# A change to a kernel

A Trainium2 kernel in raw Bass. Each change is traced through the code before it is run; then its result is given, and at the end why.

## The inputs

From the reference program:

~~~python
D_MODEL = 2048
BATCH = 1
SEQ = 256
DEPTH = 1
N_MIXERS = 2
N_HEADS = 16
HEAD_DIM = 128
N_KV_GROUPS = 4
HEADS_PER_GROUP = N_HEADS // N_KV_GROUPS
CMP_BLOCK = 32
CMP_STRIDE = 16
CMP_HIDDEN = 2 * HEAD_DIM
SEL_BLOCK = 64
SEL_TOPK = 16
WINDOW = 512
Q_BLOCK = 128
N_GATES = 3
KV_WIDTH = N_KV_GROUPS * HEAD_DIM
NSA_IN_COLS = N_HEADS * HEAD_DIM + 6 * KV_WIDTH + N_GATES * N_HEADS
REL_BUCKETS = 32
REL_MAX_DIST = 128
SSM_GROUP = 16
SSM_GROUPS = D_MODEL // SSM_GROUP
SSM_STATE = 64
D_FF = ((8 * D_MODEL + 2) // 3 + 255) // 256 * 256
N_NSA_LAYERS = (DEPTH + N_MIXERS - 1) // N_MIXERS
N_S5_LAYERS = DEPTH // N_MIXERS
RMS_EPS = 1e-6
NEG_INF = -1e30
FORCE_SCORE = 1e9
MIX_WIDTH = D_MODEL
BLOCK = 128
EPS = 1e-6
SWA_HEADS = 16
SWA_KV_HEADS = 2
SWA_HEAD_DIM = 64
SWA_GROUP = SWA_HEADS // SWA_KV_HEADS
WINDOW_2 = 128
MLA_HEADS = 8
MLA_Q_RANK = 384
MLA_KV_RANK = 128
MLA_NOPE_DIM = 128
MLA_ROPE_DIM = 64
MLA_V_DIM = 128
MLA_QK_DIM = MLA_NOPE_DIM + MLA_ROPE_DIM
def setup_inputs(seed=0):
    out = dict(first_inputs(seed))
    for name, value in second_inputs(seed + 1).items():
        if name != "x":
            out[name + "_2"] = value
    return out
def setup_inputs(seed=0):
    import zlib
    import numpy as np
    out = dict(_drawn_inputs(seed))
    spreads = {}
    factors = {'mix_norm_g': 7.388,
     'ffn_norm_g': 4.024,
     'final_norm_g': 2.806,
     'cmp_pos_k': 8.0,
     'b_mod_2': 3.729,
     'attn_norm_g_2': 8.0,
     'swa_sinks_2': 45.867,
     'rel_bias_2': 3.033,
     'mla_q_norm_g_2': 8.0,
     'mla_kv_norm_g_2': 8.0,
     'mlp_norm_g_2': 6.159,
     'final_norm_g_2': 7.775}
    for name, (base, spread) in spreads.items():
        noise = np.random.default_rng([zlib.crc32(name.encode()), seed]).standard_normal(out[name].shape)
        drawn = base * np.exp(spread * noise) if base else spread * noise
        out[name] = __import__('jax').numpy.asarray(drawn.astype(out[name].dtype))
    for name, factor in factors.items():
        out[name] = (out[name] * factor).astype(out[name].dtype)
    return out
~~~

## The kernel

This version passes the check below. Parts that the changes do not touch are left out, as marked.

~~~python
import math
from collections import deque
import numpy as np
import concourse.bass as bass
from concourse import mybir
F32 = mybir.dt.float32
F32R = mybir.dt.float32r
ALU = mybir.AluOpType
ACT = mybir.ActivationFunctionType
AX_X = mybir.AxisListType.X
S = 256
D = 2048
KT = D // 128
FF1 = 5632
FF2 = 8192
NEG = -1e30
EPS = 1e-6
NRAW = 4
KB = 1024
BASE = 16 * KB + 128
IN_NAMES = [
    "x", "rel_bias", "mix_norm_g", "ffn_norm_g", "final_norm_g", "nsa_w_in", "nsa_w_out",
# ... lines 23 to 32 left out
    def onehot(dist, far):
        t = np.zeros((33, len(dist)), np.float32)
        for i, d in enumerate(dist):
            if 0 <= d < far:
                t[bucket[d], i] = 1.0
            else:
                t[32, i] = 1.0
        return t
# ... lines 41 to 54 left out
WIDE = [("w", 0, 0, 0, 2 * S), ("w", 128, 1, 0, 2 * S)]
TOK512 = [("t0", 0, 0, 0, 512), ("t1", 0, 1, 0, 512)]
CMP = [("c", 0, 0, 0, 256)]
class Plan:
    def __init__(self):
        self.slabs, self.chunks, self.parts, self.order = [], [], [], []
        self.loads = []
        self.bank_turn = {}
        self.bank_count = {b: 0 for b in range(4, 8)}
    def slab(self, kind, arg, w, row0, kts, c0, ncol, groups, x, per=None, base=0, cols=None):
        per = per or max(1, min(8, 2048 // ncol))
        s = dict(tail={("down1z", 12): 1, ("out2", 12): 1, ("down2z", 12): 2}.get((kind, arg), 0), i=len(self.slabs), kind=kind, arg=arg, w=w, row0=row0, kts=kts, c0=c0, nc=ncol,
                 groups=groups, x=x, base=base, cols=cols or slice(c0, c0 + ncol), reg=len(self.slabs) % 2)
        s["list"] = [(s, k, min(per, kts - k), k + per >= kts) for k in range(0, kts, per)]
        self.slabs.append(s)
        return s
    def queue(self, *together):
        for i in range(max(len(s["list"]) for s in together)):
            for s in together:
                if i < len(s["list"]):
                    n = len(self.chunks)
                    _, _, nk, last = s["list"][i]
                    self.chunks.append(s["list"][i])
                    h = nk if nk == 4 and s["groups"] is WIDE else (nk + 1) // 2
                    for a, z in ((0, h), (h, nk)):
                        if z > a:
                            self.parts.append((n, a, z))
                    s["end"] = len(self.parts)
    def chain(self, chunks):
        for c in chunks:
            n = len(self.chunks)
            self.chunks.append(c)
            h = c[2] // 2
            whole = c[2] == 4 and (c[1] > 4 or c[1] == 4 and c[0]["arg"] == 1)
            self.parts += [(n, 0, 4)] if whole else [(n, 0, h), (n, h, c[2])]
    def mix(self, some, others):
        pairs = zip([c for s in some for c in s["list"]], [c for s in others for c in s["list"]])
        self.chain([c for pair in pairs for c in pair])
    def uses(self, unit, *banks):
        for b in banks:
            self.bank_turn[unit, b] = self.bank_count[b]
            self.bank_count[b] += 1
    def put(self, *unit):
        self.order.append(unit)
XTILES = [(0, 2), (2, 4), (4, 8), (8, 12), (12, 16)]
XSPLIT = {(0, 2): 2, (1, 2): 3, (0, 4): 4}
XLOAD = {0: [0], 1: [1], 3: [2], 5: [3], 6: [4]}
STEP_FIRST = (86, 110, 418)
BANKS_OF = {"toep": (5, 7), "gates": (5,), "kcc": (4,), "vcc": (5,), "cscore": (6,), "cturn": (6,), "cmpturn": (4,),
            "scores": (4, 5), "turn": (6,), "values": (7,), "vrows": (5,), "xturn": (4, 5), "rowcast": (6,)}
def make_plan():
    P = Plan()
    slab, queue, put = P.slab, P.queue, P.put
# ... lines 108 to 130 left out
    nsa_end = len(P.parts)
    def down(kind, w, row0, kts, x, pair=False):
        new = [slab(kind, 4 * i, w, row0, kts, 512 * i, 512, TOK512, x) for i in range(4)]
        if pair:
            queue(new[0], new[1])
        else:
            queue(new[0])
            queue(new[1])
        queue(new[2])
        queue(new[3])
        return new
# ... lines 142 to 159 left out
    W = "w_in_2"
# ... lines 161 to 170 left out
    def uq_columns(j):
        nope = [192 * h + c for h in (2 * j, 2 * j + 1) for c in range(128)]
        rope = [192 * h + 128 + c for h in (2 * j, 2 * j + 1) for c in range(64)]
        return nope + rope
    uq = [slab("uq", j, "w_uq_2", 0, 3, 0, 384,
               [("f", 0, 0, 0, S), ("f", 128, 0, 256, S), ("f", 256, 1, 0, S)], "cq", per=3,
               cols=uq_columns(j))
          for j in range(4)]
# ... lines 179 to 183 left out
    out2 = down("out2", "w_out_2", 0, KT, "h5", True)
# ... lines 185 to 223 left out
    side, later, every = deque(), [], []
    st = dict(split=0, cursor=0, rate=1, due=0.0, parts=0, held=[], kept=0, owing=0, gemv=0.0, credit=0.0)
# ... lines 226 to 233 left out
    def unit(*u):
        P.uses(u, *BANKS_OF.get(u[0], ()))
        if u[0] == "latent":
            P.uses(("sum", 3), 6)
        put(*u)
        if u[0] == "xturn" and u[1] == "h3":
            have["h3"] = u[2] + 4
        if u[0] == "rowcast":
            have["row"] = u[1]
            put("rowkeep", u[1])
        if u == ("rowcast", 0):
            have["rstd"] = True
            while unscaled:
                put("feat", unscaled.pop(0))
    def load(what, i):
        P.loads.append((what, i))
        put("load", len(P.loads) - 1)
        return len(P.loads) - 1
# ... lines 252 to 265 left out
    def step():
        u, done = side.popleft(), len(P.order)
        if u is None:
            return False
        if callable(u):
            u()
        else:
            unit(*u)
        return len(P.order) > done
    def flush_later():
        todo = later[:]
        later.clear()
        for u in todo:
            unit(*u)
    def tick():
        st["due"] += st["rate"]
        while st["due"] >= 1:
            st["due"] -= 1
            if side and step() and st["owing"]:
                st["owing"] = 2
        if st["owing"] == 2:
            st["owing"] = 0
            split()
    def drain():
        while side:
            step()
# ... lines 292 to 309 left out
    def make_u(x, m):
        assert have[x] == m
        put("usplit", x, m)
        have[x] = m + 2
    def make_norm(x):
        put("prod", x, normed[x])
        products.append((x, normed[x]))
        normed[x] += 1
    def parts_of_products(name):
        for p in products:
            put(name, *p)
        if name == "low":
            products.clear()
    def hook(s, kx, f, *a):
        hooks.setdefault((s["i"], kx), []).append((f, a))
    def x_ready(s, k):
# ... lines 326 to 336 left out
        elif x in ("h2", "h3", "h5", "u4", "u6"):
            while have[x] <= k:
                step()
    def row_half(s, h):
        put("half", s["i"], h)
        if s["kind"] == "down1z":
            put("gainhalf", s["arg"], h)
        else:
            put("sqhalf", 2 if s["kind"] == "out2" else 3, s["arg"], h)
    def finish_by_halves(s):
# ... lines 347 to 374 left out
        split()
    def late_norm(x, last, one, two, three, four=None):
        r = 2 if x == "h4" else 3
        for m in range(0, 12, 2):
# ... lines 379 to 401 left out
    def make_first(x):
        put("prod", x, 0)
        make_u("u" + x[1], 12)
        make_u("u" + x[1], 14)
        products.append((x, 0))
        normed[x] = 1
    def keep():
        st["kept"] += 1
# ... lines 410 to 449 left out
    def split_or_step():
        if st["split"] in step_first:
            step_first.discard(st["split"])
            st["owing"] = 1
        else:
            split()
    def run_chunk():
# ... lines 457 to 460 left out
        s, k, nk, last = P.chunks[n]
# ... lines 462 to 478 left out
        for kk in range(nk):
# ... lines 480 to 490 left out
            if kk == z - 1 and kk < nk - 1:
                split_or_step()
            if kk < nk - 1 and (s["groups"] is not WIDE or kk % 2) and s["groups"] is not CMP:
                tick()
        flush_later()
        if last:
            finish_slab(s)
        if st["kept"] == 1:
            st["kept"] = 2
        else:
            for _ in range(2 if st["kept"] == 2 else 1):
                split_or_step()
            st["kept"] = 0
        if last and s["kind"] in ("glu", "relu") and "late" not in s:
            put("hid", s["i"])
        tick()
# ... lines 507 to 515 left out
    def run(*ss):
        for _ in range(sum(len(s["list"]) for s in ss)):
            run_chunk()
    for i in range(2):
        put("h1", i)
        split()
        split()
    every.extend([None] * 8)
    every.append(lambda: side.extend([None] * 4 + [("rowsq",), ("stat", 0)] + [None] * 4 + [("rowcast", 0), ("makez", 0), ("toep",), None, None, ("zsplit", 0)]))
    every.extend([None] * 2)
    every.append(None)
    every.append(None)
    every.append(lambda: put("table_out", 0, st["cursor"]))
    every.append(lambda: put("makez", 1))
    every.extend([None] * 2)
    every.append(lambda: put("zsplit", 1))
    every.extend([None, None, lambda: put("cols")] + [None] * 8)
    every.extend(lambda i=i: put("table_in", i, st["cursor"]) for i in range(4))
    every.extend([None] * 6)
    every.append(lambda: put("table_out", 1, st["cursor"]))
    run(*nsa["kc"], *nsa["vc"])
    drain()
# ... lines 538 to 540 left out
    run(nsa["vs"], nsa["gl"], nsa["vw"])
    side.extend([("kcc",), ("vcc",), *[u for g in range(4) for u in (("vput", g), None)]])
    st["gemv"] = 0.75
    run(*nsa["q"][0:2])
    drain()
    got = {"h2": [], "h5": []}
    P.split_no, P.put_no = {}, {}
    hl_end = {"h2": nsa_end, "h5": in2_end}
    def hl_free(x, k):
        return hl_end[x] - (3 - k // 4 if x == "h2" else 0)
    P.hl_free = hl_free
    def flush(x):
        while got[x] and st["parts"] >= hl_free(x, got[x][0]):
            ks = [got[x].pop(0)]
            while got[x] and len(ks) < 4 and got[x][0] // 4 == ks[0] // 4:
                ks.append(got[x].pop(0))
            for k in ks:
                P.split_no[x, k] = st["splits"] + 1
            st["splits"] += 1
            if x == "h2":
                P.h2_splits = st["splits"]
            put("hsplit", x, ks[0], len(ks))
            have[x] = ks[-1] + 1
    st["splits"] = st["puts"] = 0
    flushing.append("h2")
    def tiles(x, k):
        return [k] if x == "h2" or k < 8 else [2 * k - 8, 2 * k - 7]
    def attention(at, lo, n, last, x):
        for i in range(lo, n + 3 if last else n):
            if i >= 1:
                def s0(i=i):
                    if i - 1 < n and at + i > 1:
                        put("soft3", at + i - 1)
                    if i >= 2 and i - 2 < n:
                        unit("turn", at + i - 2, 0)
                side.append(s0)
            def s1(i=i):
                if i < n:
                    unit("scores", at + i)
                    put("soft1", at + i)
            side.append(s1)
            def s2(i=i):
                if 0 <= i - 2 < n:
                    unit("turn", at + i - 2, 1)
                if i < n:
                    put("soft2", at + i)
                    if at + i == 0:
                        put("soft3", 0)
            side.append(s2)
            if i >= 3:
                def s3(i=i):
                    unit("values", at + i - 3)
                    put("out", at + i - 3)
                    k = i - 3
                    if at + k == 27:
                        put("warm", 1)
                    own = tiles(x, k)
                    if st["parts"] >= hl_free(x, own[0]) and (x == "h2" or k >= 8):
                        flush(x)
                        st["puts"] += 1
                        P.put_no[at + k] = st["puts"]
                        have[x] = own[-1] + 1
                    else:
                        got[x] += own
                side.append(s3)
    st["rate"], st["gemv"] = 1.3, 0.0
    for g in range(4):
        side.extend([None, None, ("cscore", g), None, None, None, ("cturn", g)])
        attention(0, 4 * g, 4 * g + 4, g == 3, "h2")
        if g < 3:
            run(*nsa["q"][2 * g + 2:2 * g + 4])
    st["rate"] = 1.6
    st["gemv"] = 0.0
    run(out1[0])
    for _ in range(2):
        run_chunk()
        next_gemv()
    run_chunk()
    run_chunk()
    st["credit"] = 0.0
    flushing.remove("h2")
    st["rate"] = 1.3
    st["gemv"] = 0.75
    run(out1[2], out1[3])
    late_norm("h4", ffn1[1][1][3], sl_qa[0], sl_qa[1], sl_ka, sl_qa[2:4])
    late_norm("h6", out2[3], *ffn2[0][0][0:4])
    for up, dn in ffn1:
        st["gemv"] = 0.74
        run(*up)
        st["gemv"] = 0.92
        side.extend([None] * 8 + [("warm", 0)])
        run(*dn)
    st["gemv"] = 0.0
    assert not gemvs
    put("atload")
    st["rate"] = 1
    run(*sl_qa[0:2])
    put("qrzero")
    run(sl_ka)
    st["rate"] = 0.8
    attention(16, 0, 8, False, "h5")
    run(*sl_qa[2:4])
    run(sl_cq)
    run(sl_ckv)
    flush("h5")
    later.append(("latent",))
    hook(uq[2], 1, put, "swap", 0)
    hook(uq[3], 1, put, "rope", 0)
    hook(ukv[0], 0, put, "swap", 1)
    hook(out2[0], 1, put, "rope", 1)
    run(*uq)
    drain()
    run(*ukv)
    st["rate"] = 1.5
    attention(16, 8, 12, True, "h5")
    run(out2[0], out2[1])
    run(out2[2], out2[3])
    for up, dn in ffn2:
        run(*up)
        run(*dn)
    assert st["cursor"] == len(P.chunks) and not side and not later and not hooks
    return P
class Waits:
    def __init__(self, e):
        self.e, self.seen = e, {}
    def wait_ge(self, sem, v):
        if v > self.seen.get(sem.num, 0):
            self.seen[sem.num] = v
            self.e.wait_ge(sem, v)
def build(nc, A, out):
    P = make_plan()
    ORDER, SLABS, CHUNKS, PARTS = P.order, P.slabs, P.chunks, P.parts
    part_end = {}
    for u, (n, a, z) in enumerate(PARTS):
        part_end[n] = u + 1
    slab_end = {}
    for n, (s, k, nk, last) in enumerate(CHUNKS):
        slab_end[s["i"]] = part_end[n]
    at = [BASE]
    def sem(name):
        return nc.alloc_semaphore(name)
    def sb(name, shape, dt=F32, offset=None):
        size = int(np.prod(shape[1:])) * 4
        if offset is None:
            offset = at[0]
            at[0] += (size + 31) // 32 * 32
        return nc.alloc_sbuf_tensor_at("m_" + name, shape, dt, offset=offset)
    ident = sb("ident", [128, 128])
# ... lines 689 to 696 left out
    std = sb("std", [128, S])
    w2_at = at[0]
    w2 = sb("w2", [128, 2, 2, 128])
    hidT = sb("hidT", [128, 2, 2, 60])
    kccT = sb("kccT", [128, 60])
    epsc = sb("epsc", [128, 1])
    eps2c = sb("eps2c", [128, 1])
# ... lines 704 to 707 left out
    SK = sb("SK", [128, 8, 4])
# ... lines 709 to 719 left out
    spare = sb("spare", [128, 1])
    R16b_at = at[0]
    R16b = sb("R16b", [16, 384])
    at[0] = (at[0] + 63) // 64 * 64
    big_at = at[0]
    xT = sb("xT", [128, KT, S])
    X = sb("X", [128, 2, D], offset=big_at)
    HL = sb("HL", [128, KT, 2, S], F32R)
    HI, LO = HL[:, :, 0, :], HL[:, :, 1, :]
    RAW = [sb(f"RAW{i}", [128, 2048]) for i in range(NRAW)]
    WHI = [sb(f"WHI{i}", [128, 1024], F32R) for i in range(4)]
    WLO = [sb(f"WLO{i}", [128, 1024], F32R) for i in range(4)]
    acc_at = at[0]
    CROW = sb("CROW", [128, D])
    U = at[0]
    assert U + 76 * KB <= 229344, (U, 229344 - U)
    def un(name, shape, kb, dt=F32):
        return sb(name, shape, dt, offset=U + int(kb * KB))
    OH = un("OH", [33, 768], 16)
    R16a = un("R16a", [16, 384], 24)
    qT = un("qT", [128, 16, S], 0)
# ... lines 741 to 752 left out
    Z = un("Z", [128, 32, 60], 68)
    ZR = [un(f"ZR{i}", [128, 256], 60 + 4 * i) for i in range(2)]
    ZHL = [un(f"ZHL{i}", [128, 32, 2, 60], 32 * i, F32R) for i in range(2)]
# ... lines 756 to 758 left out
    HIDH = un("HIDH", [128, 24, S], 0, F32R)
    HIDL = un("HIDL", [128, 24, S], 24, F32R)
    H3 = un("H3", [128, KT, 2, S], 0, F32R)
    H3H, H3L = H3[:, :, 0, :], H3[:, :, 1, :]
    HXH = un("HXH", [128, 8, S], 32, F32R)
    HXL = un("HXL", [128, 8, S], 40, F32R)
    SA = [un(f"SA{i}", [128, 4, S], 48 + 4 * i) for i in range(2)]
    HT = [un(f"HT{i}", [128, 4, S], 56 + 4 * i) for i in range(2)]
    JUNKX = un("JUNKX", [128, D], 48)
    GROW = un("GROW", [128, D], 64)
    JUNK = un("JUNK", [128, 512], 72)
    GATED = un("GATED", [128, 2, 512], 72)
    XG = un("XG", [128, 2, D], 0)
    XGT = un("XGT", [128, KT, S], 16)
# ... lines 773 to 775 left out
    CQH = un("CQH", [128, 4, S], 16, F32R)
    CQL = un("CQL", [128, 4, S], 20, F32R)
# ... lines 778 to 781 left out
    qsw = sb("qsw", [128, 4, S], offset=acc_at + 2 * KB)
# ... lines 783 to 787 left out
    CSQ = sb("CSQ", [128, 4, S], offset=big_at + 8 * KB)
    qnT = sb("qnT", [128, 8, S], offset=big_at)
    qrT = un("qrT", [128, 4, S], 56)
    KR = un("KR", [128, S], 60)
    knT = un("knT", [128, 8, S], 32)
    vb = un("vb", [128, 2, 1024], 40)
    YROW = un("YROW", [128, 2, D], 48)
# ... lines 795 to 797 left out
    region = [nc.alloc_psum_tensor(f"region{i}", [128, 2, 512], F32) for i in range(2)]
    bank = {i: nc.alloc_psum_tensor(f"bank{i}", [128, 512], F32) for i in range(4, 8)}
    ss = bank[6][:, 0:S]
    shift_rows = [nc.dram_tensor(n, [D], F32, kind="Internal").ap() for n in ("shift_in2", "shift_up2")]
    gate_rows = [nc.dram_tensor(n, [D], F32, kind="Internal").ap() for n in ("gate_out2", "gate_down2")]
    toep = [nc.dram_tensor(n, [16, 384], F32, kind="Internal").ap() for n in ("toepA", "toepB")]
# ... lines 804 to 809 left out
    l_swap, v_sin = [sem("l_swap0"), sem("l_swap1")], sem("v_sin")
# ... lines 811 to 817 left out
    a_u, v_u, a_qfix, v_qfix, a_ufix, v_ufix, v_shift = [sem(n) for n in ("a_u", "v_u", "a_qfix", "v_qfix", "a_ufix", "v_ufix", "v_shift")]
# ... lines 819 to 841 left out
    def halves(s):
        return [region[s["reg"]][:, b, :] for b in range(2)]
    def left(s):
        return region[s["reg"]][:, :, 0:S]
    def right(s):
        return region[s["reg"]][:, :, S:2 * S]
    def stacked(u, n):
        return WHI[u % 4][:, 0:96 * n].rearrange("p (k a n) -> p k a n", k=n, a=2)
    def by_token(t, n):
        a = t[:, :]
        return bass.AP(tensor=a.tensor, offset=a.offset, ap=[list(a.ap[0]), [0, n], [1, S]])
    def spread(a, n):
        return bass.AP(tensor=a.tensor, offset=a.offset, ap=[list(d) for d in a.ap] + [[0, n]])
    def from_right(a, first, n, jump=1):
        return bass.AP(tensor=a.tensor, offset=a.offset + first, ap=[list(d) for d in a.ap[:-1]] + [[-jump, n]])
    def block_sums(half):
        return bank[4][:, 256:496].rearrange("p (m h c) -> p m h c", m=2, h=2)[:, :, half, :]
    def two(b):
        return b[:, :].rearrange("p (m s) -> p m s", m=2)
    def name_slab(kind, arg=0):
        return next(s for s in SLABS if s["kind"] == kind and s["arg"] == arg)
    def freed(kind, arg=0):
        s = name_slab(kind, arg)
        return free_sem[s["free"][0]], s["free"][1]
    def ready(kind, arg=0):
        s = name_slab(kind, arg)
        return v_feat, s["feat"]
    def turn_no(unit, b):
        return P.bank_turn[unit, b]
    def filled(unit, b):
        return P.bank_turn[unit, b] + 1
    def head_tile(i):
        return ("h2", i) if i < 16 else ("h5", i - 16 if i < 24 else 2 * (i - 24) + 8)
    def unit_of(x, k):
        return k if x == "h2" else 16 + k if k < 8 else 24 + (k - 8) // 2
    def turned(i, br):
        return 2 * i + br + 1
    def tensor_program(e):
# ... lines 880 to 887 left out
        def bank_empty(unit, b):
            w.wait_ge(b_out[b], turn_no(unit, b))
        def tile_of(s, kx):
# ... lines 891 to 924 left out
            else:
                m = kx if x == "cq" else 3
                if x == "cq":
                    w.wait_ge(*freed("cq"))
                else:
                    w.wait_ge(v_latlo, 1)
# ... lines 931 to 1013 left out
        def scores(i):
# ... lines 1015 to 1021 left out
            elif i < 24:
# ... lines 1023 to 1025 left out
                else:
                    w.wait_ge(*freed("qa", h // 2))
                w.wait_ge(*freed("ka"))
                for blk, o, n in ((0, 0, 128), (1, 128, 256)):
                    for par in range(2):
# ... lines 1031 to 1035 left out
            else:
                j = i - 24
                w.wait_ge(*freed("ukv", j))
                for par in range(2):
                    for blk, o, n in ((0, 0, 128), (1, 128, 256)):
# ... lines 1041 to 1055 left out
        def turn(i, br):
            q = (i if i < 16 else i - 16) % 3
            sp = SP1[q] if i < 16 else SP2[q]
            w.wait_ge(v_p, i + 1)
            w.wait_ge(b_out[6], turn_no(("turn", i, br), 6))
            for dst, src in ((0, 512 + 128 * br), (128, 256 * br), (256, 256 * br + 128)):
                tp = e.transpose(bank[6][:, dst:dst + 128], sp[:, src:src + 128], ident[:, :])
            tp.then_inc(p_turn, 1)
        def values(i):
# ... lines 1065 to 1069 left out
            if i < 16:
                g = i // 4
                w.wait_ge(*freed("vs"))
                w.wait_ge(*freed("vw"))
                w.wait_ge(b_out[5], filled(("vcc",), 5))
                w.wait_ge(b_out[6], filled(("turn", i, 1), 6))
# ... lines 1076 to 1117 left out
        for name, *arg in ORDER:
# ... lines 1119 to 1128 left out
            elif name == "mmq":
                n, kk, q = arg
                tail_first = tail_first or (n, kk)
                weights(n, kk, half=1, quarter=q)
            elif name == "xturn":
# ... lines 1134 to 1152 left out
            elif name == "gates":
                w.wait_ge(*freed("gl"))
                bank_empty(("gates",), 5)
                e.transpose(bank[5][:, 0:96], glT[0:96, 0:128], ident[0:96, 0:96])
# ... lines 1157 to 1167 left out
                bank_empty(("kcc",), 4)
                for k in range(2):
                    mm = e.matmul(bank[4][:, 128:188], w2[:, 0, k, :], hidT[:, 0, k, :], start=k == 0, stop=k == 1, skip_group_check=True)
                mm.then_inc(p_kcc, 1)
            elif name == "vcc":
                bank_empty(("vcc",), 5)
                for k in range(2):
                    mm = e.matmul(bank[5][:, 0:128], hidV[:, k, :, :], w2[:, 1, k, :], start=k == 0, stop=k == 1,
                                  skip_group_check=True)
                mm.then_inc(p_vcc, 1)
            elif name == "cscore":
                g, = arg
                w.wait_ge(b_out[4], filled(("kcc",), 4))
                w.wait_ge(*ready("q", 2 * g + 1))
                bank_empty(("cscore", g), 6)
                for b in range(2):
                    for i in range(4):
                        n = 15 * (4 * b + i)
                        for h in range(2):
                            own = slice(64 * h, 64 * h + 64)
                            q0 = 128 * b + 64 * h
                            mm = e.matmul(bank[6][own, n:n + 15], qT[:, 4 * g + i, q0:q0 + 64], kccT[:, 15 * g:15 * g + 15],
                                          start=n == 0, stop=True, skip_group_check=True)
                mm.then_inc(p_cscore, 1)
            elif name == "cturn":
                g, = arg
                w.wait_ge(v_cp, g + 1)
                bank_empty(("cturn", g), 6)
                e.transpose(bank[6][:, 0:128], Pc[:, 0, :, :], ident[:, :])
                e.transpose(bank[6][:, 128:256], Pc[:, 1, :, :], ident[:, :]).then_inc(p_cturn, 1)
            elif name == "vrows":
                w.wait_ge(a_vt, 1)
                bank_empty(("vrows",), 5)
                e.transpose(bank[5][:, 0:128], vT2[:, 0:128], ident[:, :])
                e.transpose(bank[5][:, 128:256], vT2[:, 128:256], ident[:, :]).then_inc(p_vrows, 1)
            elif name == "latent":
                w.wait_ge(a_lat, 3)
                bank_empty(("sum", 3), 6)
                e.matmul(ss, ones[:, :], CSQ[:, 3, :], start=True, stop=True, skip_group_check=True)
                for c, ms in ((S, (0, 1, 2)), (S + 2, (3,))):
                    for h in range(2):
                        for m in ms:
                            mm = e.matmul(bank[6][:, c + h:c + h + 1], CSQ[:, m, 128 * h:128 * h + 128], ones[:, 0:1],
                                          start=False, stop=m == ms[-1], skip_group_check=True)
                mm.then_inc(p_latent, 1)
    def quarter(which, m0, h):
        if which == "h4":
            return v_gained, m0 // 2 + h + 1
        return v_x, name_slab("out1" if which == "h3" else "out2", m0)["x0"] + h + 1
    def tiles_free(x, m):
        s = name_slab("down1z" if x == "u4" else "out2", 12)
        return next(P.part_of[n, m + 1 - k][0] + 1 for n, (t, k, nk, _) in enumerate(CHUNKS) if t is s and k <= m + 1 < k + nk)
    def tiles_used(x, c):
        return part_end[P.chunk_no[name_slab(*(("qa", 1) if x == "h4" else ("relu", 1)))["i"], 4 * c]]
    def turned_no(which, m0):
        return {"h3": 0, "h4": 4, "h6": 8}[which] + m0 // 4 + 1
    def hid_buffers_free(w, s):
        h = s["hid"]
        if h < 12:
            w.wait_ge(p_part, P.out1_end)
        elif h < 22:
            w.wait_ge(p_part, P.down1_end[0])
        elif h < 34:
            w.wait_ge(p_part, P.out2_end)
        else:
            w.wait_ge(p_part, P.down2_end[0 if h < 44 else 1])
    def hid_tiles(s):
        k = 2 * s["arg"]
        if s["kind"] == "relu":
            return HIDH[:, k:k + 2, :], HIDL[:, k:k + 2, :]
        return (HI[:, k:k + 2, :], LO[:, k:k + 2, :]) if k < 16 else (HXH[:, k - 16:k - 14, :], HXL[:, k - 16:k - 14, :])
    def quarter_of(pair, h):
        return pair[h % 4 // 2][:, 2 * (h % 2):2 * (h % 2) + 2, :]
    def feat_tiles(s):
        k = 2 * s["arg"]
        return {"kc": kcT, "vc": vcT, "ks": ksT, "kw": kwT, "q": qT, "qa": qaT}[s["kind"]][:, k:k + 2, :]
    def softmax_parts(i):
        return [(br if blk else 2 + br, 256 * br if blk else 512 + 128 * br, 128 * (blk + 1), br, blk)
                for br in range(2) for blk in (1, 0)]
    def unit_buffers(i):
        local = i if i < 16 else i - 16
        return local, (SP1 if i < 16 else SP2)[local % 3], stat[:, local % 3, :, :]
    def raw_of(what, index):
        n = load_no[what, index]
        return RAW[n % NRAW], l_raw[n % NRAW], 16 * (n // NRAW + 1)
    load_no = {x: n for n, x in enumerate(P.loads)}
    def sum_read(r):
        return b_out[6], filled(("sum", r), 6)
    out_rows = out[0].rearrange("(t p) d -> p t d", p=128)
    def scalar_program(e):
# ... lines 1258 to 1262 left out
        def root(dst, src, n):
            return e.activation(dst, src, ACT.Sqrt, bias=epsc[:, 0:1], scale=1.0 / n)
        def evac(s):
# ... lines 1266 to 1316 left out
            elif kind == "ckv":
                e.activation(CQH[:, 3, :], reg[0][:, 0:S], ACT.Copy, scale=gkv[:, 0:1])
                e.activation(CSQ[:, 3, :], reg[0][:, 0:S], ACT.Square).then_inc(a_lat, 1)
            elif kind == "uq":
                j = s["arg"]
                if j >= 2:
# ... lines 1323 to 1325 left out
                w.wait_ge(v_norm, 16)
                e.activation(qrT[:, j, :], reg[1][:, 0:S], ACT.Copy).then_inc(out_sem, 1)
            elif kind == "ukv":
                j = s["arg"]
# ... lines 1330 to 1335 left out
        for u in ORDER:
# ... lines 1337 to 1351 left out
                if CHUNKS[n][0]["kind"] == "gl":
                    e.activation(stacked(u, z - a)[:, :, 0, :], raw[:, a * ncol:z * ncol].rearrange("p (k n) -> p k n", n=48),
                                 ACT.Copy).then_inc(a_hi, 1)
                    continue
                e.activation(WHI[u % 4][:, 0:(z - a) * ncol], raw[:, a * ncol:z * ncol], ACT.Copy).then_inc(a_hi, 1)
            elif name == "evac":
                evac(SLABS[arg[0]])
            elif name == "hid":
                s = SLABS[arg[0]]
                h = s["hid"]
                w.wait_ge(v_hid, h + 1)
                hid_buffers_free(w, s)
                e.activation(hid_tiles(s)[0], quarter_of(HT, h), ACT.Copy).then_inc(a_hid, 1)
            elif name == "rowsq":
                w.wait_ge(l_xrows, 16)
                for h in range(2):
                    w.wait_ge(a_rowsq, h)
                    e.activation(JUNKX[:, :], X[:, h, :], ACT.Square, accum_out=sumx[:, h:h + 1]).then_inc(a_rowsq, 1)
            elif name == "swap":
                i, = arg
                w.wait_ge(*freed("uq", 2 * i + 1))
                w.wait_ge(v_shift, 8)
                for p in range(0, 128, 32):
                    e.dma_start(qsw[p:p + 32, 2 * i:2 * i + 2, :], qrT[p ^ 32:(p ^ 32) + 32, 2 * i:2 * i + 2, :]).then_inc(l_swap[i], 16)
            elif name == "cols":
                w.wait_ge(l_crow, 16)
                e.activation(CROW[:, :], CROW[:, :], ACT.Silu).then_inc(a_cact, 1)
            elif name == "toep":
                w.wait_ge(p_toep, 1)
                e.activation(R16a[:, :], bank[5][0:16, 0:384], ACT.Copy).then_inc(b_out[5], 1)
                e.activation(R16b[:, :], bank[7][0:16, 0:384], ACT.Copy).then_inc(b_out[7], 1)
            elif name == "latent":
                w.wait_ge(p_latent, 1)
                w.wait_ge(v_rstd, 2)
                root(std[:, :], ss, 128)
                e.activation(stdl[:, 0:2], bank[6][:, S:S + 2], ACT.Sqrt, bias=eps192c[:, 0:1], scale=192.0 / 384)
                root(stdl[:, 2:4], bank[6][:, S + 2:S + 4], 128).then_inc(b_out[6], 1)
            elif name == "gates":
                w.wait_ge(b_out[5], filled(("gates",), 5))
                w.wait_ge(v_rstd, 1)
                for b in range(2):
                    for br in range(3):
# ... lines 1394 to 1423 left out
            elif name == "kcc":
                w.wait_ge(p_kcc, 1)
                e.activation(kccT[:, :], bank[4][:, 128:188], ACT.Copy).then_inc(b_out[4], 1)
            elif name == "cscore":
                g, = arg
                for b, ncm in ((0, 7), (1, 15)):
                    w.wait_ge(v_cmp, 2 * g + b + 1)
                    pv = Pc[:, b, :, 0:ncm]
                    e.activation(pv, pv, ACT.Exp).then_inc(a_cexp, 1)
            elif name == "cturn":
                g, = arg
                w.wait_ge(p_cturn, g + 1)
# ... lines 1436 to 1456 left out
            elif name == "out":
                i, = arg
                w.wait_ge(p_values, i + 1)
                if i in P.put_no:
                    w.wait_ge(p_part, P.hl_free(*head_tile(i)))
                    m = head_tile(i)[1]
                    if i < 24:
# ... lines 1464 to 1469 left out
            elif name == "hsplit":
                x, k, n = arg
                w.wait_ge(b_out[7], filled(("values", unit_of(x, k + n - 1)), 7))
                w.wait_ge(p_part, P.hl_free(x, k))
                src = qT if x == "h2" else qaT
                e.activation(HI[:, k:k + n, :], src[:, k:k + n, :], ACT.Copy).then_inc(a_hsplit, 1)
# ... lines 1476 to 1480 left out
            elif name == "qshift":
                i, = arg
                w.wait_ge(v_qfix, i + 1)
                w.wait_ge(v_shift, 4)
                for t in range(2):
                    m = 2 * i + t
                    ins = e.activation(qaT[:, m, :], qaT[:, m, :], ACT.Identity, bias=shifted[:, m:m + 1])
                ins.then_inc(a_qfix, 1)
            elif name == "ushift":
                s = SLABS[arg[0]]
                i, sa = s["arg"], quarter_of(SA, s["hid"])
                w.wait_ge(v_ufix, i + 1)
                w.wait_ge(v_shift, 8)
                for t in range(2):
                    ins = e.activation(sa[:, t, :], sa[:, t, :], ACT.Identity, bias=shifted[:, 4 + 2 * i + t:5 + 2 * i + t])
# ... lines 1496 to 1598 left out
    def vector_program(e):
# ... lines 1600 to 1608 left out
        def step(ins):
            ins.then_inc(v_step, 1)
            n_step[0] += 1
        def stepped():
            w.wait_ge(v_step, n_step[0])
# ... lines 1614 to 1712 left out
        for u in ORDER:
# ... lines 1714 to 1743 left out
            elif name == "half":
                s, h = SLABS[arg[0]], arg[1]
                if h == 0:
                    w.wait_ge(p_first, {"down1z": 1, "out2": 2, "down2z": 3}[s["kind"]])
                else:
                    w.wait_ge(p_part, slab_end[s["i"]])
# ... lines 1750 to 1757 left out
            elif name == "hid":
# ... lines 1759 to 1762 left out
                hid_buffers_free(w, s)
                e.tensor_tensor(lo, quarter_of(HT, h), hi.bitcast(F32), ALU.subtract).then_inc(v_hidlo, 1)
            elif name == "latent":
                w.wait_ge(*sum_read(3))
# ... lines 1767 to 1791 left out
            elif name == "rope":
                i, = arg
                own = slice(2 * i, 2 * i + 2)
                w.wait_ge(l_rope, 48)
                w.wait_ge(*freed("uq", 2 * i + 1))
                w.wait_ge(v_rope, i + 1)
                e.tensor_tensor(ropeQ[:, :, :], qrT[:, own, :], by_token(cosT, 2), ALU.mult)
                w.wait_ge(l_swap[i], 64)
                e.tensor_tensor(qsw[:, own, :], qsw[:, own, :], by_token(sinT, 2), ALU.mult).then_inc(v_sin, 1)
                w.wait_ge(v_sin, i + 1)
                e.tensor_tensor(qrT[:, own, :], ropeQ[:, :, :], qsw[:, own, :], ALU.add).then_inc(v_rope, 1)
            elif name == "gates":
                w.wait_ge(p_gates, 1)
# ... lines 1805 to 1939 left out
            elif name == "hsplit":
                x, k, n = arg
                w.wait_ge(b_out[7], filled(("values", unit_of(x, k + n - 1)), 7))
                w.wait_ge(p_part, P.hl_free(x, k))
                w.wait_ge(a_hsplit, P.split_no[x, k])
                src = qT if x == "h2" else qaT
# ... lines 1946 to 2010 left out
            elif name == "tail":
# ... lines 2012 to 2017 left out
                else:
                    w.wait_ge(p_part, slab_end[name_slab("down2z", 12)["i"]])
                e.tensor_tensor(GATED[:, 1, own], sums_of, GROW[:, wide], ALU.mult).then_inc(v_gmul, 1)
                n_gated[0] += 1
                w.wait_ge(v_gmul, n_gated[0])
                if q == 1:
                    w.wait_ge(v_xtail, 1)
                e.tensor_tensor(X[:, 1, wide], GATED[:, 1, own], X[:, 1, wide], ALU.add).then_inc(v_x if q else v_xtail, 1)
                if q == 0:
                    w.wait_ge(v_xtail, 1)
# ... lines 2028 to 2041 left out
            elif name == "factors":
                i, = arg
                w.wait_ge(v_mod, 16 * (2, 5)[i])
                g, c, own = ((G1c, 16, g_att2), (G2c, 64, g_mlp2))[i]
                e.scalar_tensor_tensor(g[:, :], mod[:, c:c + 16], 1.0, own, ALU.add, ALU.mult).then_inc(v_gates, 1)
            elif name == "usplit":
                x, m = arg
                w.wait_ge(a_u, m // 2 + (1 if x == "u4" else 9))
                e.tensor_tensor(LO[:, m:m + 2, :], XGT[:, m:m + 2, :], HI[:, m:m + 2, :].bitcast(F32), ALU.subtract).then_inc(v_u, 1)
            elif name == "qfix":
                i, = arg
                dst = qaT[:, 2 * i:2 * i + 2, :]
                w.wait_ge(*freed("qa", i))
                w.wait_ge(b_out[6], filled(("rowcast", 2), 6))
                e.tensor_tensor(dst, dst, by_token(rstd, 2), ALU.mult).then_inc(v_qfix, 1)
# ... lines 2057 to 2074 left out
            elif name == "shiftsum":
# ... lines 2076 to 2079 left out
                e.tensor_tensor_reduce(out=raw[:, :], in0=raw[:, :], in1=CROW[:, :], scale=0.125 if i < 4 else 1.0, scalar=0.0,
                                       op0=ALU.mult, op1=ALU.add, accum_out=shifted[:, i:i + 1]).then_inc(v_shift, 1)
            elif name == "prod":
                x, c = arg
# ... lines 2084 to 2111 left out
    def gpsimd_program(e):
# ... lines 2113 to 2122 left out
        def row_of(a):
            return bass.AP(tensor=a.tensor, offset=a.offset, ap=[[0, 128], [1, D]])
        def from_table(t, h0, n):
            return bass.AP(tensor=t.tensor, offset=t.offset + 1 + h0 * 384, ap=[[1, 128], [384, n], [1, 256]])
        for name, *arg in ORDER:
            if name == "table_out":
                t, c = arg
                w.wait_ge(b_out[5], filled(("toep",), 5))
                w.wait_ge(b_out[7], filled(("toep",), 7))
                w.wait_ge(p_part, part_end[c - 1])
                e.dma_start(toep[t], (R16a, R16b)[t][:, :]).then_inc(l_table[t], 16)
                if t == 0:
                    e.dma_start(CROW[:, :], row_of(A["c_2"][0])).then_inc(l_crow, 16)
            elif name == "table_in":
                i, c = arg
                w.wait_ge(l_table[0], 16)
                w.wait_ge(p_part, part_end[c - 1])
                e.dma_start(biasA[:, 4 * i:4 * i + 4, :], from_table(toep[0], 4 * i, 4)).then_inc(l_biasA, 16)
            elif name == "xload":
                w.wait_ge(a_h1, KT)
                w.wait_ge(v_h1, KT)
                e.dma_start(X[:, :, :], A["x_rows"]).then_inc(l_xrows, 16)
            elif name == "out" and arg == [15]:
                w.wait_ge(p_values, 16)
                e.dma_start(GROW[:, :], row_of(A["final_norm_g"][0])).then_inc(l_row[0], 16)
            elif name == "gate":
                i, = arg
                p = 3 * i + 2
                w.wait_ge(v_mod, 16 * p + 16)
                e.dma_start(gate_rows[i].rearrange("(p j) -> p j", p=128), mod[:, 16 * p:16 * p + 16]).then_inc(l_gate[i], 16)
            elif name == "shift":
                i, = arg
                p = 3 * i
                w.wait_ge(v_mod, 16 * p + 16)
                e.dma_start(shift_rows[i].rearrange("(p j) -> p j", p=128), mod[:, 16 * p:16 * p + 16]).then_inc(l_shift[i], 16)
            elif name == "shiftrow":
                i, = arg
                w.wait_ge(v_mod, 96)
                w.wait_ge(l_shift[i], 16)
                if i:
                    w.wait_ge(v_shift, 4)
                e.dma_start(CROW[:, :], row_of(shift_rows[i])).then_inc(l_shiftrow, 16)
            elif name == "out" and arg == [27]:
                w.wait_ge(p_values, 28)
                w.wait_ge(l_gate[0], 16)
                e.dma_start(GROW[:, :], row_of(gate_rows[0])).then_inc(l_row[1], 16)
            elif name == "rowcast" and arg == [3]:
                w.wait_ge(v_x, name_slab("out2", 12)["x0"] + 2)
                w.wait_ge(l_gate[1], 16)
                e.dma_start(GROW[:, :], row_of(gate_rows[1])).then_inc(l_row[2], 16)
# ... lines 2173 to 2183 left out
    def chunk_of(t, first, cells):
        return bass.AP(tensor=t.tensor, offset=t.offset + first, ap=[[cells, 128], [1, cells]])
    def sync_program(e):
        w = Waits(e)
        for n, (what, index) in enumerate(P.loads):
# ... lines 2189 to 2191 left out
            if n >= NRAW:
# ... lines 2193 to 2196 left out
                elif before == "s":
                    w.wait_ge(v_shift, i + 1)
                else:
                    w.wait_ge(v_mod, 16 * i[0] + i[1] + 1)
# ... lines 2201 to 2228 left out
        def _(e):
            tensor_program(e)
        @block.scalar
        def _(e):
            scalar_program(e)
        @block.vector
        def _(e):
            vector_program(e)
        @block.gpsimd
        def _(e):
            gpsimd_program(e)
        @block.sync
        def _(e):
            sync_program(e)
def lay_out(inputs):
# ... lines 2244 to 2247 left out
    P = make_plan()
# ... lines 2249 to 2273 left out
def kernel(**inputs):
# ... lines 2275 to 2279 left out
    A = {}
    for name, a in arrays.items():
        A[name] = nc.dram_tensor(f"in_{name}", a.shape, F32, kind="ExternalInput").ap()
    out = nc.dram_tensor("out_y", (1, S, D), F32, kind="ExternalOutput").ap()
# ... lines 2284 to 2287 left out
~~~

## The check

Each version is built for the chip and then run in the instruction-level simulator with its race detector on. The run must end, and the outputs must be finite and agree with the reference within bounds. A version can fail by a data race, a semaphore race, a deadlock, NaN or inf, wrong values, a read of memory that it has not written, or a refusal by the build. The simulator fills memory that was never written with NaN and refuses most reads of bytes that still belong to an earlier tile. The race detector takes semaphore waits and drains, with what follows from them, as order. Queue order serves between TensorE's matmuls and transposes, except in the row-tile case below; on another engine it does not order a compute instruction's write after an earlier compute instruction's read, whatever the distance. It also counts as data races, when nothing orders them, two engines on one PSUM bank and 32-partition quadrant, reads included; two matmuls from different row tiles of one tiling mode into one bank and quadrant; and two Pool instructions in which different Q7 cores both read or both write the same 16 partitions, the cores being counted from each operand's start partition. A wait on an engine's compute instruction covers its earlier compute instructions. Most reads of SBUF or PSUM bytes last written under another tensor's name are refused, padding included.

## Change 1, to the kernel above

~~~diff
--- before.py
+++ after.py
@@ -565,29 +565,32 @@
     flushing.append("h2")
     def tiles(x, k):
         return [k] if x == "h2" or k < 8 else [2 * k - 8, 2 * k - 7]
-    def attention(at, lo, n, last, x):
+    def attention(at, lo, n, last, x, since=0):
         for i in range(lo, n + 3 if last else n):
-            if i >= 1:
+            if i - 1 >= since:
                 def s0(i=i):
                     if i - 1 < n and at + i > 1:
                         put("soft3", at + i - 1)
-                    if i >= 2 and i - 2 < n:
+                    if since <= i - 2 < n:
                         unit("turn", at + i - 2, 0)
                 side.append(s0)
             def s1(i=i):
                 if i < n:
                     unit("scores", at + i)
                     put("soft1", at + i)
-            side.append(s1)
+            if at + i == 24:
+                side.extend([lambda: put("rope", 0), None, None, s1, lambda: put("rope", 1)])
+            else:
+                side.append(s1)
             def s2(i=i):
-                if 0 <= i - 2 < n:
+                if since <= i - 2 < n:
                     unit("turn", at + i - 2, 1)
                 if i < n:
                     put("soft2", at + i)
                     if at + i == 0:
                         put("soft3", 0)
             side.append(s2)
-            if i >= 3:
+            if i - 3 >= since:
                 def s3(i=i):
                     unit("values", at + i - 3)
                     put("out", at + i - 3)
@@ -595,7 +598,7 @@
                     if at + k == 27:
                         put("warm", 1)
                     own = tiles(x, k)
-                    if st["parts"] >= hl_free(x, own[0]) and (x == "h2" or k >= 8):
+                    if st["parts"] >= hl_free(x, own[0]):
                         flush(x)
                         st["puts"] += 1
                         P.put_no[at + k] = st["puts"]
@@ -605,7 +608,7 @@
                 side.append(s3)
     st["rate"], st["gemv"] = 1.3, 0.0
     for g in range(4):
-        side.extend([None, None, ("cscore", g), None, None, None, ("cturn", g)])
+        side.extend([None] * (1 if g else 2) + [("cscore", g)] + [None] * 4 + [("cturn", g)])
         attention(0, 4 * g, 4 * g + 4, g == 3, "h2")
         if g < 3:
             run(*nsa["q"][2 * g + 2:2 * g + 4])
@@ -638,21 +641,19 @@
     put("qrzero")
     run(sl_ka)
     st["rate"] = 0.8
-    attention(16, 0, 8, False, "h5")
+    attention(16, 0, 8, True, "h5")
     run(*sl_qa[2:4])
     run(sl_cq)
     run(sl_ckv)
     flush("h5")
     later.append(("latent",))
     hook(uq[2], 1, put, "swap", 0)
-    hook(uq[3], 1, put, "rope", 0)
     hook(ukv[0], 0, put, "swap", 1)
-    hook(out2[0], 1, put, "rope", 1)
     run(*uq)
     drain()
     run(*ukv)
     st["rate"] = 1.5
-    attention(16, 8, 12, True, "h5")
+    attention(16, 8, 12, True, "h5", 8)
     run(out2[0], out2[1])
     run(out2[2], out2[3])
     for up, dn in ffn2:
@@ -1183,10 +1184,10 @@
                 for b in range(2):
                     for i in range(4):
                         n = 15 * (4 * b + i)
-                        for h in range(2):
-                            own = slice(64 * h, 64 * h + 64)
-                            q0 = 128 * b + 64 * h
-                            mm = e.matmul(bank[6][own, n:n + 15], qT[:, 4 * g + i, q0:q0 + 64], kccT[:, 15 * g:15 * g + 15],
+                        for h in range(4):
+                            own = slice(32 * h, 32 * h + 32)
+                            q0 = 128 * b + 32 * h
+                            mm = e.matmul(bank[6][own, n:n + 15], qT[:, 4 * g + i, q0:q0 + 32], kccT[:, 15 * g:15 * g + 15],
                                           start=n == 0, stop=True, skip_group_check=True)
                 mm.then_inc(p_cscore, 1)
             elif name == "cturn":
@@ -1367,12 +1368,6 @@
                 for h in range(2):
                     w.wait_ge(a_rowsq, h)
                     e.activation(JUNKX[:, :], X[:, h, :], ACT.Square, accum_out=sumx[:, h:h + 1]).then_inc(a_rowsq, 1)
-            elif name == "swap":
-                i, = arg
-                w.wait_ge(*freed("uq", 2 * i + 1))
-                w.wait_ge(v_shift, 8)
-                for p in range(0, 128, 32):
-                    e.dma_start(qsw[p:p + 32, 2 * i:2 * i + 2, :], qrT[p ^ 32:(p ^ 32) + 32, 2 * i:2 * i + 2, :]).then_inc(l_swap[i], 16)
             elif name == "cols":
                 w.wait_ge(l_crow, 16)
                 e.activation(CROW[:, :], CROW[:, :], ACT.Silu).then_inc(a_cact, 1)
@@ -2145,6 +2140,12 @@
             elif name == "out" and arg == [15]:
                 w.wait_ge(p_values, 16)
                 e.dma_start(GROW[:, :], row_of(A["final_norm_g"][0])).then_inc(l_row[0], 16)
+            elif name == "swap":
+                i, = arg
+                w.wait_ge(*freed("uq", 2 * i + 1))
+                w.wait_ge(v_shift, 8)
+                for p in range(0, 128, 32):
+                    e.dma_start(qsw[p:p + 32, 2 * i:2 * i + 2, :], qrT[p ^ 32:(p ^ 32) + 32, 2 * i:2 * i + 2, :]).then_inc(l_swap[i], 16)
             elif name == "gate":
                 i, = arg
                 p = 3 * i + 2
~~~

### Trace

1. Hunks in the diff's order.
 - `attention` gains `since`; the guards on `s0`, `s2` and `s3` use it.
 - When `at + i == 24`, `s1` is wrapped as `[rope 0, None, None, s1, rope 1]`. This touches qrT, qsw, ropeQ, v_rope, v_sin and l_swap on VectorE.
 - `s3` drops `(x == "h2" or k >= 8)`, which affects `flush`, put_no and have.
 - The `cscore` padding in `side` moves by one slot.
 - `attention(16, 0, 8, False, "h5")` becomes `True`. The hooks for rope 0 and rope 1 go. The second call gets `since=8`.
 - `cscore` matmuls go from two 64-partition pieces to four 32-partition pieces in bank 6.
 - `swap` moves from scalar_program to gpsimd_program.

2. Guards for `since`. The h2 calls have since=0: `i - 1 >= 0` equals `i >= 1`, `0 <= i - 2` equals the old test, and `i - 3 >= 0` equals `i >= 3`. For `attention(16, 8, 12, True, "h5", 8)`, i runs 8 to 14. At i=8 there is no s0 and no s3. At i=9, s0 puts soft3 for 24. At i=10, turn 24 is placed. At i=11, values 24. At i=14, values 27. Each of units 24 to 27 is served once.

3. First h5 call. With last=True and n=8, `range(lo, n + 3 if last else n)` is range(0, 11). Units 16 to 23 get scores at i=0..7, turns at i=2..9 and values at i=3..10. The old call left those of units 21 to 23 to the second call, so attention units are neither lost nor doubled.

4. Question: where is `at + i == 24` true? In the second call, at=16 and i=8 gives 24, with `i < n` true (8 < 12), so s1 puts scores 24. In the first call, i also reaches 8, because the range now ends at 10. There at + i = 24 too, and s1 does nothing because 8 < 8 is false. The wrapper is not conditioned on `i < n`, so `lambda: put("rope", 0)` and `lambda: put("rope", 1)` enter `side` in the first call as well. ORDER therefore holds rope 0 and rope 1 twice. The h2 calls reach at most i=18 and never match.

5. Position of the early pair. Entries of the first call: i=0 gives 2, i=1 and 2 give 3 each (total 8), and i=3 to 7 give 4 each (total 28). At i=8, s0 is entry 29, rope 0 is entry 30, two Nones are 31 and 32, s1 is 33 and rope 1 is 34. The rest ends at 44. `tick` pops 0.8 entries per call.

6. Ticks available before uq: each of qa[2] and qa[3] has, if 16 k tiles in WIDE form with per=8, 2 chunks of 3 inner ticks plus 1, so 16 ticks for both. A 384-column cq with 16 k tiles gives one tick per k tile, 16. ckv gives about 16 more. Those slab definitions are left out, so this is an estimate: 32 ticks pop about 25 entries before ckv, and rope 0 at entry 30 falls near tick 38, inside ckv. Rope 1 at entry 34 falls near tick 43. Both are then ahead of every uq chunk in ORDER. Items added by finish_slab (left out) could delay this somewhat.

7. What VectorE does there. The branch for rope 0 runs `w.wait_ge(*freed("uq", 1))`, then `w.wait_ge(v_rope, 1)`, and later `w.wait_ge(l_swap[0], 64)`. freed("uq", 1) needs the uq evacuation, and `w.wait_ge(v_norm, 16)` is printed in evac of uq. It also needs the uq matmuls.
 The uq matmuls need the moving tiles of cq and split weights in WHI/WLO. WLO has four buffers, so weight splits cannot run arbitrarily far ahead. The VectorE work for ckv, for the later uq splits and for `latent` follows rope 0 in ORDER.
 `latent` is appended to `later` only after `run(sl_ckv)`, and VectorE's latent branch waits for the sums before it works on the latent norms. The Trainium skill states that the VectorE queue is strict FIFO, so nothing behind rope 0 can run. TensorE then waits for VectorE's output while VectorE waits for TensorE's uq result: a cycle.

8. Question: could the pair be popped late enough to escape? The latest point is `drain()` after `run(*uq)`. Rope 0 would then find uq 1 evacuated and swap 0 issued by the hook on uq[2]. Rope 1 would wait for l_swap[1]; GpSimd's swap 1 needs only freed uq 3 and v_shift 8, so that could proceed.
 The second rope 0 would then compute qrT*cos plus qsw*sin on a qrT already rotated and a qsw already multiplied by sin. Its waits all hold with stale counts, and no fresh swap occurs. That schedule ends in a race, since VectorE's add reads the qsw that its own multiply has just written behind a `v_sin` wait already met, and q for the MLA scores would be wrong as well. So the escape is from the hang only, not from failure.

9. The estimate in step 6 against that escape: the slack from entry 30 to the start of uq is about 10 ticks. Extra side items would have to exceed about 8 to pass ckv altogether. The cycle is the likelier form.

10. `s3` guard. For k < 8 in h5, `st["parts"] >= hl_free(x, own[0])` tests that the weights read from HI/LO are past in2_end. When true, `flush` and put_no are used, with ScalarE waiting `p_part` at `P.hl_free(*head_tile(i))`. Lines after that are partly left out, and no contradiction shows.

11. `cscore`. For b=1, h=3: own = 96:128, q0 = 224, slice 224:256, rhs 15 columns. The output's 32 partitions start at 96, a legal column tile. start is true at n=0 once per quadrant; the Trainium skill's PSUM page clears bits per bank and written quadrant. Other columns then find clear bits and overwrite. The contraction stays 128 rows, so there are no different row tiles. The values are unchanged.

12. `swap` on GpSimd. The same two waits travel with it, freed uq 2i+1 and v_shift 8, and four DMAs still reach 64 on l_swap[i]. Both partition ends step through dim 0, the dtype is fp32 on both sides, and there is no transpose. GpSimd's `w` is in scope. On ScalarE, later users such as ushift carry their own v_shift wait; its other lines are partly left out. Nothing faulty shows in the printed part.

13. Weighing. The doubled ropes are certain from `range(0, 11)` and the unguarded `at + i == 24`. The first copy most likely stands on VectorE ahead of the work its own wait needs, so the forecast is a deadlock. If it pops only after uq, the double rotation would give a race instead, on top of wrong values.

Verdict before the run: it deadlocks (chance of passing: 3 in 100).

### Result

The version deadlocked.

~~~text
DeadlockException: Deadlock detected!
simulate(): machine quiescent with 6 timeline(s) still parked — deadlock:
  Core 0: ACT waits for PE, PE waits for DVE, DVE waits for ACT.
  Core 0: ACT is stuck at I-15182 (Activation, kernel.py:1451): p_turn (Sem154) is 47 and must be >= 48. PE I-8291 (Matmult, kernel.py:1063) would add 1, but comes 12 instructions after I-8278, where PE is stuck; 8 more instructions would add to it.
  Core 0: PE is stuck at I-8278 (EventSemaphore, just before kernel.py:1009): v_lo (Sem187) is 433 and must be >= 434. DVE I-19143 (TensorTensor, kernel.py:1735) would add 1, but comes 5 instructions after I-19134, where DVE is stuck; 297 more instructions would add to it.
  Core 0: DVE is stuck at I-19134 (EventSemaphore, just before kernel.py:1793): r_out1 (Sem165) is 34 and must be >= 36. ACT I-15188 (Activation, kernel.py:1328) would add 1, but comes 4 instructions after I-15182, where ACT is stuck; 20 more instructions would add to it.
  Core 0: SP is stuck at I-21703 (DMACopy, kernel.py:2212): v_lo (Sem187) is 433 and must be >= 435. DVE I-19143 (TensorTensor, kernel.py:1735) would add 1, but comes 5 instructions after I-19134, where DVE is stuck; 297 more instructions would add to it.
  Core 0: PL is stuck at I-20795 (EventSemaphore, just before kernel.py:2148): r_out1 (Sem165) is 34 and must be >= 36. ACT I-15188 (Activation, kernel.py:1328) would add 1, but comes 4 instructions after I-15182, where ACT is stuck; 20 more instructions would add to it.
~~~

## Trying a fix

Step 4 found it and step 7 its form: VectorE stops before the first multiply of a stray rope 0, r_out1 at 34 of 36 (freed uq 1). ScalarE's uq evacuation stands behind p_turn 48, unit 23's second turn, and TensorE's turn stands behind VectorE's v_lo 434.

~~~diff
--- before.py
+++ after.py
@@ -579,5 +579,5 @@
                     unit("scores", at + i)
                     put("soft1", at + i)
-            if at + i == 24:
+            if at + i == 24 and i < n:
                 side.extend([lambda: put("rope", 0), None, None, s1, lambda: put("rope", 1)])
             else:
~~~

The first h5 call's tail then appends a plain, empty s1 at i=8, so each rope enters ORDER once, around scores 24 after ukv. By then uq is queued and both swaps are hooked earlier. The wide test in s3 now lets units 22 and 23 take the put_no path, whose consumers are partly left out, and swap on GpSimd has not yet run to its end. Those are the remaining risks; nothing printed contradicts them. Chance of passing: 77 in 100.

The patched version passed the check.

The message stops VectorE in the stray rope 0, and the pass without the stray pair bears that cause out: each engine's stream now runs to its end. It does not confirm which units took the `put_no` path, and no run tested the `s3` guard, `cscore` or `swap` hunk alone; the patched version was not run on a chip. This cures the fault: it adds no wait and gives up no part of the change. No other unguarded side effect shows.

## Why change 1 failed

The deciding rule comes from the code and the message: an engine's program does not pass an unmet wait, so a wait must not stand in an engine's stream ahead of that same engine's work on which the wait's producer depends, directly or through other engines. Before the change, the first h5 call ended at i=7, and the hook on `uq[3]` placed rope 0. The waits are real semaphore waits in each engine's own stream, so a chip would hang too; the chip was not run.

The trace in hindsight. The forecast was right. Step 4 decided it, finding the pair queued at i=8 where `8 < 8` is false; steps 7 and 9 reached the hang. Step 7 gave the ring as TensorE against VectorE; the message adds ScalarE as a third party.

Step 3 is false in "The old call left those of units 21 to 23": the old i=7 already turned unit 21, so of the turns and values only turns 22 and 23, and values 21 to 23, were left, with the `soft3` of unit 23. Step 10 misnames what HI and LO hold: `hsplit` writes HI from qT or qaT, and the split weights are in WHI and WLO.

Step 6's tick count rested on left-out slab lines. The message shows rope 0 ahead of VectorE's v_lo 434 and of the uq 1 evacuation. Step 8's late double rotation was not run, and the patched version lacks it, since the pair is queued once.

To carry over. When a loop's range is extended with drain trips past n, check every side effect keyed to `at + i` for an `i < n` guard, because a trip past n can match the next call's first unit and queue a wait ahead of work of the same engine that the wait needs.
